# A change to a kernel

A Trainium2 kernel in Tile. Each change is traced through the code before it is run; then its result is given, and at the end why.

## The inputs

From the reference program:

~~~python
D_MODEL = 1024
BATCH = 1
SEQ = 512
DEPTH = 1
GRID_W = 64
CTX_LEN = 256
RET_W = D_MODEL // 2
RET_HEADS = 4
RET_HEAD_DIM = RET_W // RET_HEADS
RET_CHUNK = 128
ROPE_BASE = 10000.0
ROPE_FREQS = RET_HEAD_DIM // 4
FNET_W = D_MODEL // 4
FNET_GROUPS = 4
FNET_GROUP_DIM = FNET_W // FNET_GROUPS
GMLP_W = D_MODEL // 4
GMLP_GROUPS = 4
GMLP_GROUP_DIM = GMLP_W // GMLP_GROUPS
GMLP_CHUNK = 128
N_BRANCH = 3
D_FF = 4 * D_MODEL
EPS = 1e-6
IN_W = 4 * RET_W + FNET_W + 2 * GMLP_W + N_BRANCH * D_MODEL
IN_SPLITS = (RET_W, 2 * RET_W, 3 * RET_W, 4 * RET_W, 4 * RET_W + FNET_W,
             4 * RET_W + FNET_W + GMLP_W, 4 * RET_W + FNET_W + 2 * GMLP_W)
kernel_name = "hybrid_retention_fourier_sgu_prefix_dit"
_first_inputs = setup_inputs
_narrow_inputs = setup_inputs
~~~

The reference program's inputs, by name, type and shape:

~~~text
x: float32 [1, 512, 1024]
c: float32 [1, 1024]
ctx: float32 [1, 256, 1024]
c_ctx: float32 [1024]
w_mod: float32 [1, 1024, 6144]
b_mod: float32 [1, 6144]
g_pre_mix: float32 [1, 1024]
g_post_mix: float32 [1, 1024]
g_pre_mlp: float32 [1, 1024]
g_post_mlp: float32 [1, 1024]
w_in: float32 [1, 1024, 5888]
ret_decay_logit: float32 [1, 2, 4]
sgu_w_s: float32 [1, 4, 128, 128]
sgu_b_s: float32 [1, 4, 128]
sgu_norm: float32 [1, 256]
w_branch_a: float32 [1, 512, 1024]
w_branch_b: float32 [1, 256, 1024]
w_branch_c: float32 [1, 256, 1024]
w_out: float32 [1, 1024, 1024]
w_up: float32 [1, 1024, 4096]
w_down: float32 [1, 4096, 1024]
~~~

## The kernel

This version passes the check below. Parts that the changes do not touch are left out, as marked.

~~~python
from contextlib import ExitStack
import numpy as np
import concourse.bass as bass
import concourse.tile as tile
from concourse import mybir
from concourse._compat import with_exitstack
F32 = mybir.dt.float32
F32R = mybir.dt.float32r
BF16 = mybir.dt.bfloat16
F16 = mybir.dt.float16
AF = mybir.ActivationFunctionType
ALU = mybir.AluOpType
AX = mybir.AxisListType
P = 128
D = 1024
KT = D // P
L = 512
LC = 256
H = 4
HD = 128
EPS = 1e-6
@with_exitstack
def kernel_body(ctx: ExitStack, tc: tile.TileContext, i: dict, out: bass.AP):
    nc = tc.nc
    V, S, PE, G = nc.vector, nc.scalar, nc.tensor, nc.gpsimd
    const = ctx.enter_context(tc.tile_pool(name="const", bufs=1))
    slot_pool = ctx.enter_context(tc.tile_pool(name="slots", bufs=28))
    aux_pool = ctx.enter_context(tc.tile_pool(name="aux", bufs=9))
    raw_pool = ctx.enter_context(tc.tile_pool(name="raw", bufs=3))
    hi_pool = ctx.enter_context(tc.tile_pool(name="whi", bufs=3))
    lo_pool = ctx.enter_context(tc.tile_pool(name="wlo", bufs=3))
    work = ctx.enter_context(tc.tile_pool(name="work", bufs=5))
    small = ctx.enter_context(tc.tile_pool(name="small", bufs=1))
    psum = ctx.enter_context(tc.tile_pool(name="psum", bufs=8, space=bass.MemoryType.PSUM))
    def slot(shape, dt, name):
        return slot_pool.tile(shape, dt, name=name, tag="s")
    def aux(shape, dt, name):
        return aux_pool.tile(shape, dt, name=name, tag="a")
    def bank(name="ps"):
        return psum.tile([P, 512], F32, name=name, tag="ps")
    def tmp(name, n=512):
        return work.tile([P, n], F32, name=name, tag="t")
    def f32(ap):
        return ap.bitcast(F32)
    ctx.enter_context(tc.manual_schedule(engines={mybir.EngineType.PE, mybir.EngineType.SP}))
    plan = ([("kq", k) for k in range(KT)] + [("u", 0), ("u", 1), ("vs", 0), ("vs", 1), ("f", 0), ("f", 1)]
            + [("gate", 0)] + [("v", a) for a in range(4)] + [("gate", 1)] + [("dft_l", a) for a in range(4)] + [("gate", 2)]
            + [("v", a) for a in range(4, 8)] + [("k", a) for a in range(4)])
    for h in range(H):
        plan += [("g", h), ("gate", 3 + 2 * h), ("gate", 4 + 2 * h)]
    for n in range(11, 24):
        plan += [("gate", n)] + ([("out", n - 16)] if 16 <= n < 20 else [])
    plan += [("abc", m) for m in range(KT)] + [("out", m) for m in range(4, KT)]
    plan += [("upr", k) for k in range(KT)] + [("up", KT + m) for m in range(KT)]
    for q in range(1, 4):
        plan += [("down", KT * (q - 1) + m) for m in range(KT)]
        plan += [("up", KT * (q + 1) + m) for m in range(KT)] if q < 3 else []
    plan += [("down", 24 + m) for m in range(KT)]
    index = {key: n for n, key in enumerate(plan)}
    place = {("out", m): aux for m in range(4)}
    place[("out", 7)] = slot
    place.update({("upr", k): aux if 2 <= k <= 5 else slot for k in range(KT)})
    place.update({("down", 24 + m): slot for m in range(6)})
    source = {"kq": "w_kq", "u": "w_u", "vs": "w_vs", "f": "w_f", "gate": "w_gate", "v": "w_v", "dft_l": "dft_l",
              "k": "w_k", "g": "w_g", "out": "w_out", "abc": "w_abc", "upr": "w_up0", "up": "w_up", "down": "w_down"}
    ready = {}
    fetched = [0]
    latest = [None]
    def fetch(later=False):
        key = plan[fetched[0]]
        fetched[0] += 1
        where = place.get(key)
        size = 516 if key[0] == "dft_l" else 1024
        raw = raw_pool.tile([P, size], F32, name="raw", tag="raw")
        nc.sync.dma_start(out=raw, in_=i[source[key[0]]][{"v": key[1] % 4, "up": key[1] - KT}.get(key[0], key[1])])
        hi = where([P, 1024], F32R, "rhi") if where else hi_pool.tile([P, size], F32R, name="whi", tag="whi")
        with tc.high_priority(offset=30):
            S.activation(out=hi, in_=raw, func=AF.Copy)
        lo = where([P, 1024], F32R, "rlo") if where else lo_pool.tile([P, size], F32R, name="wlo", tag="wlo")
        ready[key] = (hi, lo)
        rest = lambda: V.tensor_tensor(out=lo, in0=raw, in1=f32(hi), op=ALU.subtract)
        if later:
            return rest
        with tc.high_priority(offset=30):
            return rest()
    def prefetch(kind, n):
        while fetched[0] <= index[kind, n]:
            fetch()
    def chunk(kind, n, ahead=2):
        key = (kind, n)
        while fetched[0] < min(len(plan), index[key] + 1 + ahead):
            fetch()
        return ready.pop(key)
    def split(dst_hi, dst_lo, src):
        S.activation(out=dst_hi, in_=src, func=AF.Copy)
        V.tensor_tensor(out=dst_lo, in0=src, in1=f32(dst_hi), op=ALU.subtract)
    def mm3(ps, w, x, first, last):
        PE.matmul(ps, w[0], x[0], start=first, stop=False)
        PE.matmul(ps, w[0], x[1], start=False, stop=False)
        latest[0] = PE.matmul(ps, w[1], x[0], start=False, stop=last)
    def hl(t, sl=slice(None)):
        return t[:, 0, sl], t[:, 1, sl]
    def product(ps, w, xs_, sl=slice(None)):
        for k in range(KT):
            ks = slice(128 * k, 128 * k + 128)
            mm3(ps, (w[0][:, ks], w[1][:, ks]), hl(xs_[k], sl), k == 0, k == KT - 1)
    xs, wmod1 = [], []
    def load_x(a):
        t = slot([P, 2, L], F32, "x")
        nc.sync.dma_start(out=t, in_=i["xT"][:, 2 * a:2 * a + 2, :])
        xs.append(t)
    def xk(k):
        return xs[k // 2][:, k % 2, :]
    def load_wmod1(k, j):
        if j == 1:
            wmod1.append({})
        wmod1[k][j] = slot([P, D], F32, "wmod1")
        nc.sync.dma_start(out=wmod1[k][j], in_=i["w_modT"][j, k])
    ones_r = const.tile([P, P], F32R, name="ones")
    G.memset(f32(ones_r), 1.0)
    ones = f32(ones_r)
    eps_c = const.tile([P, 1], F32, name="eps_c")
    G.memset(eps_c, EPS)
    eps_h = const.tile([P, 1], F32, name="eps_h")
    G.memset(eps_h, -0.5 * EPS)
    probe = const.tile([P, 1], F32, name="probe")
    prologue = tc.manual_schedule(engines={mybir.EngineType.DVE, mybir.EngineType.Activation, mybir.EngineType.Pool})
    prologue.__enter__()
    c8 = aux([8, 2 * P + KT], F32, "c8")
    nc.scalar.dma_start(out=c8, in_=i["c"])
    c8, sel = c8[:, 0:2 * P].rearrange("a (j p) -> a j p", j=2), c8[:, 2 * P:]
    vecs = const.tile([P, 10, KT], F32, name="vecs")
    nc.gpsimd.dma_start(out=vecs, in_=i["vecs"])
    xl = small.tile([P, 8], F32, name="xl")
    nc.gpsimd.dma_start(out=xl, in_=i["logit"])
    G_PRE, G_POST, G_PRE2, G_POST2 = range(6, 10)
    for a in range(4):
# ... lines 138 to 140 left out
    def keep_warm(n):
        ps = bank("warm")
        for _ in range(n):
            PE.matmul(ps, ones, ones.unsqueeze(1).broadcast_to([P, 4, P]), start=True, stop=True)
    s8 = aux([8, 2, P], F32, "s8")
    def silu8():
        S.activation(out=s8, in_=c8, func=AF.Sigmoid)
        V.tensor_tensor(out=s8, in0=s8, in1=c8, op=ALU.mult)
    def spread(j):
        pbs = [bank(), bank()]
        for k in range(KT):
            PE.matmul(pbs[k // 4][:, 128 * (k % 4):128 * (k % 4) + 128], sel[:, k:k + 1].broadcast_to([KT, P]), s8[:, j],
                      start=True, stop=True)
        return pbs
    def keep(dst, pbs, hhs=range(2)):
        for hh in hhs:
            S.copy(out=dst[:, 512 * hh:512 * hh + 512], in_=pbs[hh])
    def rstd(sums, n, size, r, between=None):
        step = size // len(sums)
        r0, w, a = tmp("r0", size), tmp("w", size), tmp("a", size)
        cuts = [slice(step * e, step * e + step) for e in range(len(sums))]
        for sl, ss in zip(cuts, sums):
            S.activation(out=r0[:, sl], in_=ss, func=AF.Abs_reciprocal_sqrt, scale=1.0 / n, bias=eps_c)
            if between:
                S.activation(out=w[:, sl], in_=ss, func=AF.Identity, scale=-0.5 / n, bias=eps_h)
            else:
                V.tensor_scalar(out=w[:, sl], in0=ss, scalar1=-0.5 / n, scalar2=-0.5 * EPS, op0=ALU.mult, op1=ALU.add)
        for sl in cuts:
            S.activation(out=a[:, sl], in_=r0[:, sl], func=AF.Square)
        if between:
            between()
        for sl in cuts:
            V.tensor_tensor(out=a[:, sl], in0=a[:, sl], in1=w[:, sl], op=ALU.mult)
        for sl in cuts:
            V.scalar_tensor_tensor(out=r[:, sl], in0=a[:, sl], scalar=1.5, in1=r0[:, sl], op0=ALU.add, op1=ALU.mult)
    cb = const.tile([P, D], F32, name="cb")
    mod = const.tile([P, 6, KT], F32, name="mod")
    modc = const.tile([P, 2, KT], F32, name="modc")
    gs1 = const.tile([P, KT], F32, name="gs1")
    gs1c = const.tile([P, KT], F32, name="gs1c")
    def matvec(wt, cvec, bias_col, dst_col, keep=False):
        prod = work.tile([P, D], BF16, name="prod", tag="t") if keep else wt
        return V.tensor_tensor_reduce(out=prod, in0=wt, in1=cvec, scale=1.0, scalar=bias_col,
                               op0=ALU.mult, op1=ALU.add, accum_out=dst_col)
    def scale_col(dst, sc, g):
        V.scalar_tensor_tensor(out=dst, in0=sc, scalar=1.0, in1=g, op0=ALU.add, op1=ALU.mult)
    def scaled(xr, x, gs, r):
        V.scalar_tensor_tensor(out=xr, in0=x, scalar=gs, in1=r, op0=ALU.mult, op1=ALU.mult)
    def shifted(hi, lo, xr, sh):
        S.activation(out=hi, in_=xr, func=AF.Identity, bias=sh)
        return lambda: V.scalar_tensor_tensor(out=lo, in0=xr, scalar=sh, in1=f32(hi), op0=ALU.add, op1=ALU.subtract)
    def matvec1(k, j):
        matvec(wmod1[k][j], cb, vecs[:, j, k:k + 1], mod[:, j, k:k + 1], keep=True)
        if j == 1:
            scale_col(gs1[:, k:k + 1], mod[:, 1, k:k + 1], vecs[:, G_PRE, k:k + 1])
    S.activation(out=probe, in_=eps_c, func=AF.Sigmoid)
    ssx = [bank("ssx")[:, 0:256] for _ in range(2)]
    def x_squares(a):
        sq = aux([P, 2, L], F32, "sq")
        if a < 3:
            S.activation(out=sq[:, 0], in_=xs[a][:, 0], func=AF.Square)
            V.tensor_tensor(out=sq[:, 1], in0=xs[a][:, 1], in1=xs[a][:, 1], op=ALU.mult)
        else:
            S.activation(out=sq, in_=xs[a], func=AF.Square)
        V.tensor_tensor(out=sq[:, 0], in0=sq[:, 0], in1=sq[:, 1], op=ALU.add)
        for e in range(2):
            PE.matmul(ssx[e], ones, sq[:, 0, 256 * e:256 * e + 256], start=a == 0, stop=a == 3)
    keep_warm(3)
    silu8()
    pbs = spread(0)
    x_squares(0)
    S.activation(out=probe, in_=eps_c, func=AF.Abs_reciprocal_sqrt)
# ... lines 213 to 216 left out
    matvec1(0, 1)
    rx = aux([P, L], F32, "rx")
    rstd(ssx, D, L, rx, lambda: matvec1(0, 0))
    ccb = aux([P, D], F32, "ccb")
    pbc = spread(1)
    keep_warm(3)
    hs = []
    def scale_x(k, parts=1):
        xr = tmp("xr")
        for e in range(parts):
            sl = slice(L // parts * e, L // parts * (e + 1))
            scaled(xr[:, sl], xk(k)[:, sl], gs1[:, k:k + 1], rx[:, sl])
        return xr
    def make_h(k, xr, parts=1):
        h = slot([P, 2, L], F32R, "h")
        hs.append(h)
        cuts = [slice(L // parts * e, L // parts * (e + 1)) for e in range(parts)]
        rests = [shifted(h[:, 0, sl], h[:, 1, sl], xr[:, sl], mod[:, 0, k:k + 1]) for sl in cuts]
        return lambda: [rest() for rest in rests]
    lg = const.tile([P, 8], F32, name="lg")
    lgn = const.tile([P, 8], F32, name="lgn")
    def log_sigmoid():
        ax, y, z, z2, pp = (small.tile([P, 8], F32, name=f"ls{n}", tag=f"v{n}") for n in range(5))
        G.tensor_scalar(out=ax, in0=xl, scalar1=-1.0, scalar2=None, op0=ALU.mult)
        V.tensor_tensor(out=ax, in0=ax, in1=xl, op=ALU.max)
        yield
        S.activation(out=y, in_=ax, func=AF.Exp, scale=-1.0)
        yield
        V.tensor_scalar(out=z, in0=y, scalar1=2.0, scalar2=None, op0=ALU.add)
        V.reciprocal(out=z, in_=z)
        G.tensor_tensor(out=z, in0=z, in1=y, op=ALU.mult)
        G.tensor_tensor(out=z2, in0=z, in1=z, op=ALU.mult)
        G.tensor_scalar(out=pp, in0=z2, scalar1=1.0 / 23.0, scalar2=None, op0=ALU.mult)
        for n in range(21, 1, -2):
            G.tensor_scalar(out=pp, in0=pp, scalar1=1.0 / n, scalar2=None, op0=ALU.add)
            G.tensor_tensor(out=pp, in0=pp, in1=z2, op=ALU.mult)
        G.tensor_scalar(out=pp, in0=pp, scalar1=1.0, scalar2=None, op0=ALU.add)
        G.tensor_tensor(out=pp, in0=pp, in1=z, op=ALU.mult)
        G.tensor_scalar(out=pp, in0=pp, scalar1=-2.0, scalar2=None, op0=ALU.mult)
        G.tensor_scalar(out=xl, in0=xl, scalar1=0.0, scalar2=None, op0=ALU.min)
        G.tensor_tensor(out=lg, in0=xl, in1=pp, op=ALU.add)
        G.tensor_scalar(out=lgn, in0=lg, scalar1=-1.0, scalar2=None, op0=ALU.mult)
# ... lines 259 to 263 left out
    xr = scale_x(0, 2)
# ... lines 265 to 300 left out
    def background(n=1):
        for _ in range(n):
            if bg:
                j, k = bg.pop(0)
                t = raw_pool.tile([P, D], F32, name="wmod2", tag="wmod2", bufs=2)
                load = nc.gpsimd.dma_start(out=t, in_=i["w_modT"][j, k])
                tc.add_manual_dep(load.ins, latest[0].ins.name,
                                  mybir.DependencyInfo(mybir.DependencyClass.Sync, mybir.DependencyReason.DATA))
                loaded.append((t, j, k))
            if len(loaded) > 1 or (loaded and not bg):
                t, j, k = loaded.pop(0)
                matvec(t, cb, vecs[:, j, k:k + 1], mod[:, j, k:k + 1])
    kq_rot = [None] * H
    def rope(n):
        if n < H:
            kq_rot[n] = slot([P, 2, L], F32, "kq")
        table, dst, ps = (tabk, tabq)[n // H], kq_rot[n % H][:, n // H], kq[n]
        b = tmp("rb")
        with tc.high_priority(offset=60):
            V.tensor_tensor(out=dst, in0=ps, in1=table[:, 0], op=ALU.mult)
        S.copy(out=b[0:64], in_=ps[64:128])
        S.copy(out=b[64:128], in_=ps[0:64])
        V.tensor_tensor(out=b, in0=b, in1=table[:, 1], op=ALU.mult)
        V.tensor_tensor(out=dst, in0=dst, in1=b, op=ALU.add)
    hcs, xcs = [], []
    def context_matvec(k):
        with tc.issue_after(last_split.ins):
            for j in range(2):
                matvec(wmod1[k][j], ccb, vecs[:, j, k:k + 1], modc[:, j, k:k + 1])
        scale_col(gs1c[:, k:k + 1], modc[:, 1, k:k + 1], vecs[:, G_PRE, k:k + 1])
    def context_load():
        for a in range(2):
            t = aux([P, 4, LC], F32, "xc")
            nc.sync.dma_start(out=t, in_=i["ctxT"][:, 4 * a:4 * a + 4, :])
            xcs.append(t)
        acc = tmp("sqc_sum").rearrange("p (a c) -> p a c", a=2)
        for a in range(2):
            sq = aux([P, 4, LC], F32, "sqc")
            S.activation(out=sq, in_=xcs[a], func=AF.Square)
            V.tensor_tensor(out=sq[:, 0:2], in0=sq[:, 0:2], in1=sq[:, 2:4], op=ALU.add)
            V.tensor_tensor(out=acc[:, a], in0=sq[:, 0], in1=sq[:, 1], op=ALU.add)
        return acc
    rc = aux([P, LC], F32, "rc")
    def context_rstd(acc):
        ssc = bank()
        for a in range(2):
            PE.matmul(ssc[:, 0:LC], ones, acc[:, a], start=a == 0, stop=a == 1)
        rstd([ssc[:, 0:LC]], D, LC, rc)
    def context_h(k):
        xr = tmp("xrc", LC)
        scaled(xr, xcs[k // 4][:, k % 4], gs1c[:, k:k + 1], rc)
        if k % 2 == 0:
            t = slot([P, 2, 2, LC], F32R, "hc")
            hcs.extend([t[:, 0], t[:, 1]])
        shifted(hcs[k][:, 0], hcs[k][:, 1], xr, modc[:, 0, k:k + 1])()
    ug = slot([P, 2, L], F32, "ug")
    def u_proj(j):
        ps = bank()
        product(ps, chunk("u", j), hs)
        S.activation(out=ug[:, j], in_=ps, func=AF.Gelu_apprx_tanh)
# ... lines 361 to 382 left out
    def f_proj(j):
        ps = bank()
        product(ps, chunk("f", j), hs)
        t = slot([P, 2, L], F32R, "fT")
        split(t[:, 0], t[:, 1], ps)
        fT.append(t)
    gsil = {}
    def g_proj(h):
        ps = bank()
        product(ps, chunk("g", h), hs)
        if h % 2 == 0:
            gsil[h // 2] = slot([P, 2, L], F32, "gsil")
        dst = gsil[h // 2][:, h % 2]
        S.activation(out=dst, in_=ps, func=AF.Sigmoid)
        V.tensor_tensor(out=dst, in0=dst, in1=ps, op=ALU.mult)
    gates = {}
    def gate(n):
        ps = bank()
        product(ps, chunk("gate", n), hs)
        if n % 2 == 0:
            gates[n] = slot([P, 2, L], F32, "gate")
        S.activation(out=gates[n - n % 2][:, n % 2], in_=ps, func=AF.Sigmoid)
    sguT = []
    gn = const.tile([P, 2], F32, name="gn")
    bsb = aux([P, 2, P], F32, "bsb")
    def sgu_prepare():
# ... lines 409 to 416 left out
        S.activation(out=sq, in_=vg3, func=AF.Square)
        ss, w, r0, a = (small.tile([P, 16], F32, name=f"sv{n}", tag=f"v{n}") for n in range(4))
        V.tensor_reduce(out=ss, in_=sq, axis=AX.X, op=ALU.add)
        V.tensor_scalar(out=w, in0=ss, scalar1=-0.5 / 64, scalar2=-0.5 * EPS, op0=ALU.mult, op1=ALU.add)
        S.activation(out=r0, in_=ss, func=AF.Abs_reciprocal_sqrt, scale=1.0 / 64, bias=eps_c)
        V.tensor_tensor(out=a, in0=r0, in1=r0, op=ALU.mult)
        V.tensor_tensor(out=a, in0=a, in1=w, op=ALU.mult)
        V.scalar_tensor_tensor(out=r0, in0=a, scalar=1.5, in1=r0, op0=ALU.add, op1=ALU.mult)
        V.tensor_tensor(out=vg3, in0=vg3, in1=r0.unsqueeze(2).broadcast_to([P, 16, 64]), op=ALU.mult)
# ... lines 426 to 451 left out
    def fourier_load():
        dc = tmp("dc")
        nc.sync.dma_start(out=dc, in_=i["dft_c"])
        split(dch[:, 0], dch[:, 1], dc)
# ... lines 456 to 476 left out
        S.copy(out=b, in_=pb)
# ... lines 478 to 489 left out
    v_tok = [slot([P, 2, 512], F32, "v") for _ in range(2)]
    def token_rows(kind, first, hh, pss, a):
        w = chunk(kind, first + a)
        for kk in range(2):
            k = 2 * a + kk
            sl = slice(512 * kk, 512 * kk + 512)
            for t, ps in enumerate(pss):
                mm3(ps, hl(hh[k], slice(128 * t, 128 * t + 128)), (w[0][:, sl], w[1][:, sl]), k == 0, k == KT - 1)
    posd = small.tile([P, 2, 2, 1], F32, name="posd")
    def context_weights():
        nc.sync.dma_start(out=posd.rearrange("p a b c -> p (a b c)"), in_=i["pos_state"])
        ws = small.tile([P, 2, 2, 4], F32, name="wstate")
        V.tensor_tensor(out=ws, in0=posd.broadcast_to([P, 2, 2, 4]),
                        in1=lg.rearrange("p (d h) -> p d h", d=2).unsqueeze(1).broadcast_to([P, 2, 2, 4]), op=ALU.mult)
        S.activation(out=ws, in_=ws, func=AF.Exp)
        V.tensor_scalar(out=ws, in0=ws, scalar1=float(HD) ** -0.5, scalar2=None, op0=ALU.mult)
        return ws
    def context_states(ws, pk, pc):
        vct = aux([P, 2, 512], F32, "vc")
        for t in range(2):
            S.copy(out=vct[:, t], in_=pc[t])
        kws = [aux([P, 2, 512], F32, "kw") for _ in range(2)]
        for d in range(2):
            for t in range(2):
                V.tensor_tensor(out=kws[d][:, t].rearrange("p (h e) -> p h e", h=4),
                                in0=pk[t].rearrange("p (h e) -> p h e", h=4),
                                in1=ws[:, t, d].unsqueeze(2).broadcast_to([P, 4, P]), op=ALU.mult)
        return kws, vct
    def context_products(kws, vct):
        st = [slot([P, 2, 512], F32R, "state") for _ in range(2)]
        for d in range(2):
            ps = bank()
            for h in range(4):
                hsl = slice(128 * h, 128 * h + 128)
                for t in range(2):
                    PE.matmul(ps[:, hsl], kws[d][:, t, hsl], vct[:, t, hsl], start=t == 0, stop=t == 1)
            split(st[d][:, 0], st[d][:, 1], ps)
        return st
# ... lines 528 to 530 left out
    def ret_prepare(h):
        e = aux([P, 896], F32, "strip")
        V.tensor_scalar(out=e, in0=dpos, scalar1=lgn[:, 4 + h:5 + h], scalar2=None, op0=ALU.mult)
        V.scalar_tensor_tensor(out=e, in0=dpos, scalar=lg[:, h:h + 1], in1=e, op0=ALU.mult, op1=ALU.min)
        S.activation(out=e, in_=e, func=AF.Exp)
        parts = []
        for j in range(2):
            t = aux([P, 2, L], F32R, f"kqs{j}")
            split(t[:, 0], t[:, 1], kq_rot[h][:, j])
            parts.append(t)
        return e, parts[0], parts[1]
# ... lines 542 to 555 left out
    def ret_scores(h, strip, kT, qT):
        pT = []
        for s in range(4):
            ps = bank()
            mm3(ps, hl(kT, slice(128 * s, 128 * s + 128)), hl(qT), True, True)
            t = aux([P, 2, 512], F32R, "pT")
            d = tmp("pd")
            V.tensor_tensor(out=d, in0=ps, in1=strip[:, 384 - 128 * s:896 - 128 * s], op=ALU.mult)
            split(t[:, 0], t[:, 1], d)
            pT.append(t)
        return pT
    def ret_out(h, qdec, vh, pT):
        po = bank()
        hsl = slice(128 * h, 128 * h + 128)
        for d in range(2):
            mm3(po, hl(state[d], hsl), hl(qdec[d]), d == 0, False)
        for s in range(4):
            mm3(po, (vh[:, 0, s], vh[:, 1, s]), hl(pT[s]), False, s == 3)
        sq = tmp("osq")
        S.activation(out=sq, in_=po, func=AF.Square)
        parts = [work.tile([P, L], F32R, name="osqr", tag="t") for _ in range(2)]
        split(parts[0], parts[1], sq)
        return po, parts
    def ret_norm(h, po, sq):
        ss = bank()
        for n in range(2):
            PE.matmul(ss, ones_r, sq[n], start=n == 0, stop=n == 1)
        r = tmp("ro")
        rstd([ss], HD, L, r)
        V.tensor_tensor(out=r, in0=r, in1=po, op=ALU.mult)
        V.tensor_tensor(out=r, in0=r, in1=gsil[h // 2][:, h % 2], op=ALU.mult)
        t = slot([P, 2, L], F32R, "retT")
        split(t[:, 0], t[:, 1], r)
        retT.append(t)
    rope(0)
    rope(1)
# ... lines 592 to 615 left out
    for k in range(4):
        context_h(k)
    px = [bank() for _ in range(4)]
    for a in range(4):
        token_rows("v", 0, hs, px, a)
        if a == 1:
            wsh, vn = sgu_prepare()
    for t in range(4):
        S.copy(out=v_tok[t // 2][:, t % 2], in_=px[t])
    ptk = fourier_channels()
    nc.sync.dma_start(out=pos, in_=i["pos"])
    for k in range(4, 8):
        context_h(k)
# ... lines 629 to 632 left out
    gate(2)
    pc = [bank() for _ in range(2)]
    pk = [bank() for _ in range(2)]
    for a in range(4):
        token_rows("v", 4, hcs, pc, a)
# ... lines 638 to 640 left out
    kws, vct = context_states(ws, pk, pc)
    prev = None
    for h in range(H):
        pts = ret_scores(h, *dec)
        if h == 0:
# ... lines 646 to 648 left out
            ops = ret_prepare_out(0)
        else:
            g_proj(h)
            ret_norm(h - 1, *prev)
            gate(3 + 2 * h)
        background()
        prev = ret_out(h, *ops, pts)
        if h + 1 < H:
            dec = ret_prepare(h + 1)
        gate(4 + 2 * h)
        background()
        if h + 1 < H:
            ops = ret_prepare_out(h + 1)
    gate(11)
    ret_norm(3, *prev)
    background()
    for n in range(12, 24):
        gate(n)
        background(2 if n < 16 else 1)
    while len(bg) > 7 or len(loaded) > 1:
        background()
    gg1 = const.tile([P, KT], F32, name="gg1")
    gs2 = const.tile([P, KT], F32, name="gs2")
    gg2 = const.tile([P, KT], F32, name="gg2")
    V.tensor_tensor(out=gg1, in0=mod[:, 2], in1=vecs[:, G_POST], op=ALU.mult)
    scale_col(gs2, mod[:, 4], vecs[:, G_PRE2])
    branch_in = retT + fourT + sguT
    merged = []
    for m in range(KT):
        w = chunk("abc", m)
        pss = [bank() for _ in range(3)]
        for k in (4, 5, 6, 7, 0, 1, 2, 3):
            b = 0 if k < 4 else (1 if k < 6 else 2)
            sl = slice(128 * k, 128 * k + 128)
            mm3(pss[b], (w[0][:, sl], w[1][:, sl]), hl(branch_in[k]), k in (0, 4, 6), k in (3, 5, 7))
        acc = []
        for b in (1, 2, 0):
            n = 8 * b + m
            t = tmp(f"mg{b}")
            V.tensor_tensor(out=t, in0=pss[b], in1=gates[n - n % 2][:, n % 2], op=ALU.mult)
            acc.append(t)
            if b != 1:
                V.tensor_tensor(out=acc[0], in0=acc[0], in1=t, op=ALU.add)
        t = slot([P, 2, L], F32R, "merged")
        split(t[:, 0], t[:, 1], acc[0])
        merged.append(t)
    HT = L // 2
    halves = [slice(0, HT), slice(HT, L)]
    def add_squares(acc, src, first):
        if first:
            S.activation(out=acc, in_=src, func=AF.Square)
        else:
            q = work.tile([P, 2, HT], F32, name="sqh", tag="t")
            with tc.high_priority(offset=150):
                S.activation(out=q, in_=src, func=AF.Square)
                V.tensor_tensor(out=acc, in0=acc, in1=q, op=ALU.add)
    def total(acc):
        ps = bank()
        with tc.high_priority(offset=150):
            V.tensor_tensor(out=acc[:, 0], in0=acc[:, 0], in1=acc[:, 1], op=ALU.add)
        PE.matmul(ps[:, 0:HT], ones, acc[:, 0], start=True, stop=True)
        return ps[:, 0:HT]
    def over(r, n):
        return r.unsqueeze(1).broadcast_to([P, n, HT])
    xs.clear()
    for a in range(4):
        load_x(a)
    wo = {}
    ys = {}
    sums = [aux([P, 2, 2, HT], F32, "sums") for _ in range(2)]
    h2 = [slot([P, 2, L], F32R, "h2") for _ in range(KT)]
    def out_proj(half, m):
        if half == 0:
            wo[m] = chunk("out", m)
        if m % 4 == 0:
            ys[half, m // 4] = slot([P, 4, HT], F32, "y")
        ps = bank()
        product(ps[:, 0:HT], wo[m], merged, halves[half])
        y = ys[half, m // 4]
        S.activation(out=y[:, m % 4], in_=ps[:, 0:HT], func=AF.Copy)
        if m % 2 == 1:
            add_squares(sums[half][:, 0], y[:, m % 4 - 1:m % 4 + 1], m == 1)
            for n in (m - 1, m):
                S.activation(out=y[:, n % 4], in_=y[:, n % 4], func=AF.Copy, scale=gg1[:, n:n + 1])
    def mix_residual(half):
        r = tmp("ry", HT)
        rstd([total(sums[half][:, 0])], D, HT, r)
        for a in range(4):
            y = ys[half, a // 2]
            x = xs[a][:, :, halves[half]]
            if a % 2 == 0:
                V.tensor_tensor(out=y, in0=y, in1=over(r, 4), op=ALU.mult)
            V.tensor_tensor(out=x, in0=x, in1=y[:, 2 * (a % 2):2 * (a % 2) + 2], op=ALU.add)
            add_squares(sums[half][:, 1], x, a == 0)
    def mlp_input(half):
        r = tmp("rx2", HT)
        rstd([total(sums[half][:, 1])], D, HT, r)
        for m in range(KT):
            if m % 2 == 0:
                pair = work.tile([P, 2, HT], F32, name="xr2", tag="t")
            xr = pair[:, m % 2]
            scaled(xr, xk(m)[:, halves[half]], gs2[:, m:m + 1], r)
            last_lo[0] = shifted(h2[m][:, 0, halves[half]], h2[m][:, 1, halves[half]], xr, mod[:, 3, m:m + 1])()
    hidden = {}
    def activate(n, sl, ps):
        r = tmp("relu", sl.stop - sl.start)
        S.activation(out=r, in_=ps, func=AF.Relu)
        S.activation(out=r, in_=r, func=AF.Square)
        split(hidden[n][:, 0, sl], hidden[n][:, 1, sl], r)
    def up(q, m):
        n = KT * q + m
        w = chunk("up", n)
        hidden[n] = (aux if q % 2 else slot)([P, 2, L], F32R, "a2")
        ps = bank()
        product(ps, w, h2)
        activate(n, slice(0, L), ps)
    last_lo = [None]
    wu = []
    pus = {}
    def up_first(half, k):
        if half == 0:
            wu.append(chunk("upr", k, min(3, 7 - k)))
        if k == 0:
            pus[half] = [bank("pu") for _ in range(4)]
        w = wu[k]
        x = hl(h2[k], halves[half])
        parts = ((0, 0), (1, 0), (0, 1))
        for m, (a, b) in ([(m, p) for p in parts for m in range(KT)] if k == 0 else
                          [(m, p) for m in range(KT) for p in parts]):
            ps = pus[half][m // 2][:, HT * (m % 2):HT * (m % 2) + HT]
            latest[0] = PE.matmul(ps, w[a][:, 128 * m:128 * m + 128], x[b],
                                  start=k == 0 and (a, b) == parts[0] and m % 2 == 0,
                                  stop=k == KT - 1 and (a, b) == parts[2], skip_group_check=True)
    def up_first_done(half):
        for m in range(KT):
            if half == 0:
                hidden[m] = slot([P, 2, L], F32R, "a2")
            activate(m, halves[half], pus[half][m // 2][:, HT * (m % 2):HT * (m % 2) + HT])
    for m in range(KT):
        out_proj(0, m)
    out_proj(1, 0)
    mix_residual(0)
    for m in range(1, 6):
        out_proj(1, m)
        prefetch("upr", min(m, 4))
    mlp_input(0)
    for m in range(6, 8):
        out_proj(1, m)
    up_first(0, 0)
    up_first(0, 1)
    mix_residual(1)
    for k in range(2, 7):
        up_first(0, k)
    mlp_input(1)
    up_first(0, 7)
    up_first_done(0)
    for k in range(KT):
        up_first(1, k)
        with tc.issue_after(last_lo[0].ins):
            prefetch("up", KT + min(k // 2, 2))
    up_first_done(1)
    y2 = [slot([P, 2, L], F32, "y2") for _ in range(4)]
    def yk(m):
        return y2[m // 2][:, m % 2]
    def down(q, m):
        ps = bank()
        product(ps, chunk("down", KT * q + m), [hidden[KT * q + k] for k in range(KT)])
        if q == 0:
            S.copy(out=yk(m), in_=ps)
        else:
            V.tensor_tensor(out=yk(m), in0=yk(m), in1=ps, op=ALU.add)
    for m in range(KT):
        up(1, m)
        background()
    V.tensor_tensor(out=gg2, in0=mod[:, 5], in1=vecs[:, G_POST2], op=ALU.mult)
    for q in range(1, 4):
        for m in range(KT):
            down(q - 1, m)
        if q < 3:
            for m in range(KT):
                up(q + 1, m)
    wd = {}
    last_squares = []
    sums2 = aux([P, 2, 2, HT], F32, "sums2")
    def last_down(half, m):
        if half == 0:
            wd[m] = chunk("down", 24 + m)
        ps = bank()
        product(ps[:, 0:HT], wd[m], [hidden[24 + k] for k in range(KT)], halves[half])
        y = yk(m)[:, halves[half]]
        V.tensor_tensor(out=y, in0=y, in1=ps[:, 0:HT], op=ALU.add)
        if half == 1 and m >= 6:
            q = tmp("sql", HT)
            S.activation(out=q, in_=y, func=AF.Square)
            last_squares.append(q)
            S.activation(out=y, in_=y, func=AF.Copy, scale=gg2[:, m:m + 1])
        elif m % 2 == 1:
            y = y2[m // 2]
            add_squares(sums2[:, half], y[:, :, halves[half]], m == 1)
            for e in range(2):
                S.activation(out=y[:, e, halves[half]], in_=y[:, e, halves[half]], func=AF.Copy,
                             scale=gg2[:, m - 1 + e:m + e])
    def finish(half, ss):
        r = tmp("ry2", HT)
        rstd([ss], D, HT, r)
        for a in range(4):
            y, x = y2[a][:, :, halves[half]], xs[a][:, :, halves[half]]
            V.tensor_tensor(out=y, in0=y, in1=over(r, 2), op=ALU.mult)
            (G if half == 1 and a % 2 == 0 else V).tensor_tensor(out=x, in0=x, in1=y, op=ALU.add)
            nc.sync.dma_start(out=out[:, 2 * a:2 * a + 2, halves[half]], in_=x)
    for m in range(KT):
        last_down(0, m)
    last_down(1, 0)
    finish(0, total(sums2[:, 0]))
    for m in range(1, 7):
        last_down(1, m)
    ss = bank()[:, 0:HT]
    V.tensor_tensor(out=sums2[:, 1, 0], in0=sums2[:, 1, 0], in1=sums2[:, 1, 1], op=ALU.add)
    V.tensor_tensor(out=sums2[:, 1, 0], in0=sums2[:, 1, 0], in1=last_squares[0], op=ALU.add)
    last_down(1, 7)
    PE.matmul(ss, ones, sums2[:, 1, 0], start=True, stop=False)
    PE.matmul(ss, ones, last_squares[1], start=False, stop=True)
    finish(1, ss)
def _tiles(w):
    kt, m = w.shape[0] // P, w.shape[1] // P
    return np.ascontiguousarray(w.reshape(kt, P, m, P).transpose(2, 1, 0, 3)).reshape(m, P, kt * P)
def _rows(w, per):
    kt, m = w.shape[0] // P, w.shape[1]
    return np.ascontiguousarray(w.reshape(kt // per, per, P, m).transpose(0, 2, 1, 3)).reshape(kt // per, P, per * m)
def _constants():
    f8 = np.float64
    t = np.arange(L)
    freqs = (10000.0 ** (-np.arange(32, dtype=f8) / 32)).astype(np.float32)
    ang = np.concatenate([(t // 64).astype(np.float32)[None] * freqs[:, None],
                          (t % 64).astype(np.float32)[None] * freqs[:, None]], axis=0).astype(f8)
    cos, sin = np.cos(ang), np.sin(ang)
    base = np.stack([np.concatenate([cos, cos]), np.concatenate([-sin, sin])], axis=1)
    rope = np.stack([base * HD ** -0.5, base], axis=1).astype(np.float32)
    b = 2 * np.pi * (np.outer(np.arange(64), np.arange(33)) % 64) / 64
    dft_c = np.zeros((2, P, 2, P))
    for g in range(4):
        row, col = slice(64 * (g % 2), 64 * (g % 2) + 64), slice(4 + 31 * g, 35 + 31 * g)
        dft_c[g // 2, row, 0, g], dft_c[g // 2, row, 1, g] = np.cos(b[:, 0]), np.cos(b[:, 32])
        dft_c[g // 2, row, 0, col], dft_c[g // 2, row, 1, col] = np.cos(b[:, 1:32]), np.sin(b[:, 1:32])
    dft_c = dft_c.transpose(1, 0, 2, 3).reshape(P, 512)
    al = 2 * np.pi * (np.outer(t, np.arange(258)) % L) / L
    sc = 1.0 / np.sqrt(L * 64.0)
    dft_l = np.concatenate([np.cos(al) * sc, np.sin(al) * sc], axis=1).reshape(4, P, 516)
    p = np.arange(P)[:, None]
    pos = np.concatenate([np.arange(896)[None] - 384 - p, np.broadcast_to(np.concatenate([t + 1, L - t]), (P, 2 * L))], axis=1)
    s = p + 128 * np.arange(2)[None]
    pos_state = np.stack([LC - 1 - s, s], axis=2).reshape(P, 4)
    out = dict(rope=rope, dft_c=dft_c, dft_l=dft_l, pos_state=pos_state)
    out = {k: np.ascontiguousarray(v, dtype=np.float32) for k, v in out.items()}
    out["pos"] = pos.astype(np.float16)
    return out
def _fourier_rows(w):
    g, c = np.arange(4)[:, None], np.arange(1, 32)[None]
    return w[np.concatenate([64 * np.arange(4), (64 * g + c).ravel(), 64 * np.arange(4) + 32, (64 * g + 64 - c).ravel()])]
def _layout(a):
    def cols(v):
        return v.reshape(-1, KT, P).transpose(2, 0, 1)
# ... lines 911 to 913 left out
    arr = {
        "c": np.concatenate([a["c"].reshape(8, P), a["c_ctx"].reshape(8, P), np.eye(8, dtype=np.float32)], axis=1),
        "logit": np.broadcast_to(a["ret_decay_logit"].reshape(1, 8), (P, 8)),
        "xT": a["x"][0].T.reshape(KT, P, L).transpose(1, 0, 2),
        "ctxT": a["ctx"][0].T.reshape(KT, P, LC).transpose(1, 0, 2),
        "vecs": np.concatenate([cols(a["b_mod"][0])] + [cols(a[n][0]) for n in
                               ("g_pre_mix", "g_post_mix", "g_pre_mlp", "g_post_mlp")], axis=1),
        "g_norm": a["sgu_norm"][0].reshape(2, P).T,
        "w_modT": a["w_mod"][0].T.reshape(6, KT, P, D),
        "w_kq": _rows(np.concatenate([k, q], axis=1), 1),
        "w_v": _rows(v, 2),
        "w_k": _rows(k, 2),
        "w_vs": _rows(vs, 4),
        "w_g": _tiles(g), "w_f": _tiles(f), "w_u": _tiles(u), "w_gate": _tiles(gt),
        "w_sT": a["sgu_w_s"][0].transpose(2, 0, 1).reshape(P, 4 * P),
        "b_s": np.repeat(a["sgu_b_s"][0].reshape(2, 2, P).transpose(1, 0, 2), 64, axis=0),
        "w_abc": _tiles(np.concatenate([a["w_branch_a"][0], _fourier_rows(a["w_branch_b"][0]), a["w_branch_c"][0]], axis=0)),
        "w_out": _tiles(a["w_out"][0]),
        "w_up0": _rows(a["w_up"][0][:, :D], 1),
        "w_up": _tiles(a["w_up"][0][:, D:]),
        "w_down": np.concatenate([_tiles(a["w_down"][0][D * n:D * n + D]) for n in range(4)]),
    }
    arr.update(_constants())
    return {n: np.ascontiguousarray(v) for n, v in arr.items()}
def kernel(**inputs):
    import concourse.bacc as _bacc
    from concourse.bass_utils import run_bass_kernel_spmd as _run
    arr = _layout({n: np.asarray(v) for n, v in inputs.items()})
    nc = _bacc.Bacc("TRN2", target_bir_lowering=False, num_devices=1)
    aps = {n: nc.dram_tensor(f"in_{n}", v.shape, mybir.dt.from_np(v.dtype), kind="ExternalInput").ap()
           for n, v in arr.items()}
    out = nc.dram_tensor("out_y", (P, KT, L), F32, kind="ExternalOutput").ap()
    with tile.TileContext(nc) as tc:
        kernel_body(tc, aps, out)
    r = _run(nc, [{f"in_{n}": v for n, v in arr.items()}], core_ids=[0])
# ... lines 949 to 951 left out
~~~

## The check

Each version is built for the chip and then run in the instruction-level simulator with its race detector on. The run must end, and the outputs must be finite and agree with the reference within bounds. A version can fail by a data race, a semaphore race, a deadlock, NaN or inf, wrong values, a read of memory that it has not written, or a refusal by the build. The simulator fills memory that was never written with NaN and refuses most reads of bytes that still belong to an earlier tile. Tile gives a tile its slot at its first write; tiles of one tag take their slots in the order in which the code first writes them, while other ready work may be reordered; a deadlock over slots is found when the kernel is built.

## Change 1, to the kernel above

~~~diff
--- before.py
+++ after.py
@@ -51,18 +51,13 @@
     for n in range(11, 24):
         plan += [("gate", n)] + ([("out", n - 16)] if 16 <= n < 20 else [])
     plan += [("abc", m) for m in range(KT)] + [("out", m) for m in range(4, KT)]
-    plan += [("upr", k) for k in range(KT)] + [("up", KT + m) for m in range(KT)]
-    for q in range(1, 4):
-        plan += [("down", KT * (q - 1) + m) for m in range(KT)]
-        plan += [("up", KT * (q + 1) + m) for m in range(KT)] if q < 3 else []
-    plan += [("down", 24 + m) for m in range(KT)]
+    plan += [("upa", u) for u in range(KT)] + [("down", m) for m in range(4 * KT)]
     index = {key: n for n, key in enumerate(plan)}
     place = {("out", m): aux for m in range(4)}
     place[("out", 7)] = slot
-    place.update({("upr", k): aux if 2 <= k <= 5 else slot for k in range(KT)})
     place.update({("down", 24 + m): slot for m in range(6)})
     source = {"kq": "w_kq", "u": "w_u", "vs": "w_vs", "f": "w_f", "gate": "w_gate", "v": "w_v", "dft_l": "dft_l",
-              "k": "w_k", "g": "w_g", "out": "w_out", "abc": "w_abc", "upr": "w_up0", "up": "w_up", "down": "w_down"}
+              "k": "w_k", "g": "w_g", "out": "w_out", "abc": "w_abc", "upa": "w_up", "down": "w_down"}
     ready = {}
     fetched = [0]
     latest = [None]
@@ -72,7 +67,7 @@
         where = place.get(key)
         size = 516 if key[0] == "dft_l" else 1024
         raw = raw_pool.tile([P, size], F32, name="raw", tag="raw")
-        nc.sync.dma_start(out=raw, in_=i[source[key[0]]][{"v": key[1] % 4, "up": key[1] - KT}.get(key[0], key[1])])
+        nc.sync.dma_start(out=raw, in_=i[source[key[0]]][{"v": key[1] % 4, "upa": 2 * key[1]}.get(key[0], key[1])])
         hi = where([P, 1024], F32R, "rhi") if where else hi_pool.tile([P, size], F32R, name="whi", tag="whi")
         with tc.high_priority(offset=30):
             S.activation(out=hi, in_=raw, func=AF.Copy)
@@ -103,7 +98,9 @@
     def product(ps, w, xs_, sl=slice(None)):
         for k in range(KT):
             ks = slice(128 * k, 128 * k + 128)
-            mm3(ps, (w[0][:, ks], w[1][:, ks]), hl(xs_[k], sl), k == 0, k == KT - 1)
+            x = xs_[k]
+            x = (x[0][:, sl], x[1][:, sl]) if isinstance(x, tuple) else hl(x, sl)
+            mm3(ps, (w[0][:, ks], w[1][:, ks]), x, k == 0, k == KT - 1)
     xs, wmod1 = [], []
     def load_x(a):
         t = slot([P, 2, L], F32, "x")
@@ -716,7 +713,6 @@
     wo = {}
     ys = {}
     sums = [aux([P, 2, 2, HT], F32, "sums") for _ in range(2)]
-    h2 = [slot([P, 2, L], F32R, "h2") for _ in range(KT)]
     def out_proj(half, m):
         if half == 0:
             wo[m] = chunk("out", m)
@@ -740,93 +736,194 @@
                 V.tensor_tensor(out=y, in0=y, in1=over(r, 4), op=ALU.mult)
             V.tensor_tensor(out=x, in0=x, in1=y[:, 2 * (a % 2):2 * (a % 2) + 2], op=ALU.add)
             add_squares(sums[half][:, 1], x, a == 0)
+    full, parts = {}, {}
+    def in_parts(name, src, where):
+        hi, lo = where([P, 4, HT], F32R, "bhi"), where([P, 4, HT], F32R, "blo")
+        S.activation(out=hi, in_=src, func=AF.Copy)
+        V.tensor_tensor(out=lo, in0=src, in1=f32(hi), op=ALU.subtract)
+        parts[name] = (hi, lo)
     def mlp_input(half):
         r = tmp("rx2", HT)
         rstd([total(sums[half][:, 1])], D, HT, r)
-        for m in range(KT):
-            if m % 2 == 0:
-                pair = work.tile([P, 2, HT], F32, name="xr2", tag="t")
-            xr = pair[:, m % 2]
-            scaled(xr, xk(m)[:, halves[half]], gs2[:, m:m + 1], r)
-            last_lo[0] = shifted(h2[m][:, 0, halves[half]], h2[m][:, 1, halves[half]], xr, mod[:, 3, m:m + 1])()
-    hidden = {}
-    def activate(n, sl, ps):
-        r = tmp("relu", sl.stop - sl.start)
-        S.activation(out=r, in_=ps, func=AF.Relu)
-        S.activation(out=r, in_=r, func=AF.Square)
-        split(hidden[n][:, 0, sl], hidden[n][:, 1, sl], r)
-    def up(q, m):
-        n = KT * q + m
-        w = chunk("up", n)
-        hidden[n] = (aux if q % 2 else slot)([P, 2, L], F32R, "a2")
-        ps = bank()
-        product(ps, w, h2)
-        activate(n, slice(0, L), ps)
-    last_lo = [None]
-    wu = []
-    pus = {}
-    def up_first(half, k):
-        if half == 0:
-            wu.append(chunk("upr", k, min(3, 7 - k)))
-        if k == 0:
-            pus[half] = [bank("pu") for _ in range(4)]
-        w = wu[k]
-        x = hl(h2[k], halves[half])
-        parts = ((0, 0), (1, 0), (0, 1))
-        for m, (a, b) in ([(m, p) for p in parts for m in range(KT)] if k == 0 else
-                          [(m, p) for m in range(KT) for p in parts]):
-            ps = pus[half][m // 2][:, HT * (m % 2):HT * (m % 2) + HT]
-            latest[0] = PE.matmul(ps, w[a][:, 128 * m:128 * m + 128], x[b],
-                                  start=k == 0 and (a, b) == parts[0] and m % 2 == 0,
-                                  stop=k == KT - 1 and (a, b) == parts[2], skip_group_check=True)
-    def up_first_done(half):
-        for m in range(KT):
+        for j in range(2):
+            b = full[j, half] = slot([P, 4, HT], F32, "h2")
+            for m in range(4 * j, 4 * j + 4):
+                if m % 2 == 0:
+                    pair = work.tile([P, 2, HT], F32, name="xr2", tag="t")
+                xr = pair[:, m % 2]
+                scaled(xr, xk(m)[:, halves[half]], gs2[:, m:m + 1], r)
+                S.activation(out=b[:, m % 4], in_=xr, func=AF.Identity, bias=mod[:, 3, m:m + 1])
             if half == 0:
-                hidden[m] = slot([P, 2, L], F32R, "a2")
-            activate(m, halves[half], pus[half][m // 2][:, HT * (m % 2):HT * (m % 2) + HT])
+                in_parts(("B11", "B21")[j], b, slot)
+    def mlp_sums():
+        b11, b12, b21, b22 = full[0, 0], full[0, 1], full[1, 0], full[1, 1]
+        n2 = slot([P, 4, HT], F32, "n2")
+        V.tensor_tensor(out=b11, in0=b11, in1=b12, op=ALU.subtract)
+        V.scalar_tensor_tensor(out=n2, in0=b11, scalar=-1.0, in1=b22, op0=ALU.mult, op1=ALU.subtract)
+        in_parts("T2", n2, aux)
+        V.tensor_tensor(out=b12, in0=b22, in1=b12, op=ALU.subtract)
+        in_parts("T3", b12, aux)
+        in_parts("T1", b11, aux)
+        V.scalar_tensor_tensor(out=b21, in0=n2, scalar=-1.0, in1=b21, op0=ALU.mult, op1=ALU.subtract)
+        in_parts("T4", b21, aux)
+        in_parts("B22", b22, slot)
+    raw_hidden, hidden = {}, {}
+    weights = {}
+    def unit_weights(u):
+        w1, w2 = i["w_up"][2 * u], i["w_up"][2 * u + 1]
+        lower, upper = slice(0, 512), slice(512, 1024)
+        r1 = raw_pool.tile([P, D], F32, name="r1", tag="raw")
+        nc.sync.dma_start(out=r1, in_=w1)
+        r2 = raw_pool.tile([P, D], F32, name="r2", tag="raw")
+        nc.sync.dma_start(out=r2, in_=w2)
+        yield
+        if (u, "a") not in weights:
+            a = hi_pool.tile([P, D], F32R, name="whi", tag="whi"), lo_pool.tile([P, D], F32R, name="wlo", tag="wlo")
+            with tc.high_priority(offset=30):
+                split(*a, r1)
+            weights[u, "a"] = a
+        nc.gpsimd.dma_start(out=r2[:, lower], in_=w2[:, upper], accum_op=ALU.add)
+        yield
+        x = raw_pool.tile([P, 512], F32, name="s2", tag="wmod2", bufs=2)
+        with tc.high_priority(offset=30):
+            V.tensor_tensor(out=x, in0=r2[:, lower], in1=r1[:, lower], op=ALU.add)
+        nc.gpsimd.dma_start(out=r1[:, lower], in_=w2[:, lower], accum_op=ALU.add)
+        yield
+        b = hi_pool.tile([P, D], F32R, name="whi", tag="whi"), lo_pool.tile([P, D], F32R, name="wlo", tag="wlo")
+        with tc.high_priority(offset=30):
+            split(b[0][:, lower], b[1][:, lower], x)
+            split(b[0][:, upper], b[1][:, upper], r1[:, lower])
+        weights[u, "b"] = b
+        nc.gpsimd.dma_start(out=x, in_=w1[:, upper], accum_op=ALU.add)
+        yield
+        c = hi_pool.tile([P, D], F32R, name="whi", tag="whi"), lo_pool.tile([P, D], F32R, name="wlo", tag="wlo")
+        with tc.high_priority(offset=30):
+            split(*c, r2)
+        weights[u, "c"] = c
+        yield
+        d = hi_pool.tile([P, D], F32R, name="whi", tag="whi"), lo_pool.tile([P, D], F32R, name="wlo", tag="wlo")
+        with tc.high_priority(offset=30):
+            split(d[0][:, lower], d[1][:, lower], x)
+        weights[u, "d"] = d
+        yield
+    steps_of = {}
+    def prepare(u, n):
+        if u is None:
+            return
+        if u not in steps_of:
+            steps_of[u] = [unit_weights(u), 0]
+        while steps_of[u][1] < n:
+            next(steps_of[u][0])
+            steps_of[u][1] += 1
+    def seventh(ps, u, w, upper, x, first=False):
+        hi, lo = weights[u, w]
+        for k in range(4):
+            ks = slice(512 * upper + 128 * k, 512 * upper + 128 * k + 128)
+            for n, (a, b) in enumerate(((hi, 0), (hi, 1), (lo, 0))):
+                latest[0] = PE.matmul(ps, a[:, ks], parts[x][b][:, k], start=first and k == 0 and n == 0,
+                                      stop=k == 3 and n == 2, skip_group_check=True)
+    chain = {}
+    urgent = dict(offset=100)
+    N1, N2 = halves
+    def unit_first(u):
+        if u not in chain:
+            chain[u] = bank("chain")[:, 0:HT]
+        t = raw_hidden[u] = slot([P, 2, L], F32, "ru")
+        seventh(chain[u], u, "a", 0, "B11", True)
+        with tc.high_priority(**urgent):
+            S.copy(out=t[:, 0, N1], in_=chain[u])
+        p2 = bank()[:, 0:HT]
+        seventh(p2, u, "a", 1, "B21", True)
+        with tc.high_priority(**urgent):
+            V.tensor_tensor(out=t[:, 0, N1], in0=t[:, 0, N1], in1=p2, op=ALU.add)
+    def unit_rest(u):
+        t, ch = raw_hidden[u], chain[u]
+        following = None if u in (7, 11, 15) else u + 1
+        side = bank()[:, 0:HT]
+        prepare(following, 1)
+        seventh(ch, u, "b", 0, "T2")
+        with tc.high_priority(**urgent):
+            S.activation(out=t[:, 1, N1], in_=ch, func=AF.Copy, scale=-1.0)
+        seventh(side, u, "b", 1, "T3", True)
+        with tc.high_priority(**urgent):
+            S.activation(out=t[:, 1, N2], in_=side, func=AF.Copy, scale=-1.0)
+        prepare(following, 3)
+        seventh(ch, u, "c", 0, "T1")
+        with tc.high_priority(**urgent):
+            V.tensor_tensor(out=t[:, 1, N2], in0=t[:, 1, N2], in1=ch, op=ALU.subtract)
+        seventh(side, u, "c", 1, "T4")
+        with tc.high_priority(**urgent):
+            V.tensor_tensor(out=t[:, 1, N1], in0=t[:, 1, N1], in1=side, op=ALU.subtract)
+        prepare(following, 5)
+        seventh(ch, u, "d", 0, "B22")
+        with tc.high_priority(**urgent):
+            S.copy(out=t[:, 0, N2], in_=ch)
+        prepare(following, 6)
+        V.scalar_tensor_tensor(out=t, in0=t, scalar=0.0, in1=t, op0=ALU.max, op1=ALU.mult)
+    def split_hidden(u):
+        t = raw_hidden.pop(u)
+        hi, lo = slot([P, 2, L], F32R, "ahi"), slot([P, 2, L], F32R, "alo")
+        split(hi, lo, t)
+        for e in range(2):
+            hidden[2 * u + e] = (hi[:, e], lo[:, e])
     for m in range(KT):
         out_proj(0, m)
     out_proj(1, 0)
     mix_residual(0)
     for m in range(1, 6):
         out_proj(1, m)
-        prefetch("upr", min(m, 4))
     mlp_input(0)
     for m in range(6, 8):
         out_proj(1, m)
-    up_first(0, 0)
-    up_first(0, 1)
+    def early(pair):
+        ps = bank("chain")
+        for u in (2 * pair, 2 * pair + 1):
+            weights[u, "a"] = chunk("upa", u, min(2, 7 - u))
+            chain[u] = ps[:, halves[u % 2]]
+            t = raw_hidden[u] = slot([P, 2, L], F32, "ru")
+            seventh(chain[u], u, "a", 0, "B11", u % 2 == 0)
+        for u in (2 * pair, 2 * pair + 1):
+            p2 = bank()[:, 0:HT]
+            seventh(p2, u, "a", 1, "B21", True)
+            t = raw_hidden[u][:, 0, N1]
+            S.copy(out=t, in_=chain[u])
+            V.tensor_tensor(out=t, in0=t, in1=p2, op=ALU.add)
+    early(0)
     mix_residual(1)
-    for k in range(2, 7):
-        up_first(0, k)
+    early(1)
     mlp_input(1)
-    up_first(0, 7)
-    up_first_done(0)
-    for k in range(KT):
-        up_first(1, k)
-        with tc.issue_after(last_lo[0].ins):
-            prefetch("up", KT + min(k // 2, 2))
-    up_first_done(1)
+    early(2)
+    early(3)
+    mlp_sums()
+    prepare(0, 6)
+    for u in range(KT):
+        unit_rest(u)
+        if u < 4:
+            split_hidden(u)
+        background()
     y2 = [slot([P, 2, L], F32, "y2") for _ in range(4)]
     def yk(m):
         return y2[m // 2][:, m % 2]
     def down(q, m):
         ps = bank()
-        product(ps, chunk("down", KT * q + m), [hidden[KT * q + k] for k in range(KT)])
+        product(ps, chunk("down", KT * q + m, min(2, 7 - m)), [hidden[KT * q + k] for k in range(KT)])
         if q == 0:
             S.copy(out=yk(m), in_=ps)
         else:
             V.tensor_tensor(out=yk(m), in0=yk(m), in1=ps, op=ALU.add)
-    for m in range(KT):
-        up(1, m)
-        background()
     V.tensor_tensor(out=gg2, in0=mod[:, 5], in1=vecs[:, G_POST2], op=ALU.mult)
-    for q in range(1, 4):
+    for q in range(3):
         for m in range(KT):
-            down(q - 1, m)
-        if q < 3:
-            for m in range(KT):
-                up(q + 1, m)
+            down(q, m)
+            if q < 2 and m >= 4:
+                prepare(8 + 4 * q, m - 3)
+                if m == 7:
+                    prepare(8 + 4 * q, 6)
+        for u in range(4 * q + 4, 4 * q + 8):
+            split_hidden(u)
+            if q < 2:
+                unit_first(u + 4)
+                unit_rest(u + 4)
     wd = {}
     last_squares = []
     sums2 = aux([P, 2, 2, HT], F32, "sums2")
@@ -929,8 +1026,7 @@
         "b_s": np.repeat(a["sgu_b_s"][0].reshape(2, 2, P).transpose(1, 0, 2), 64, axis=0),
         "w_abc": _tiles(np.concatenate([a["w_branch_a"][0], _fourier_rows(a["w_branch_b"][0]), a["w_branch_c"][0]], axis=0)),
         "w_out": _tiles(a["w_out"][0]),
-        "w_up0": _rows(a["w_up"][0][:, :D], 1),
-        "w_up": _tiles(a["w_up"][0][:, D:]),
+        "w_up": _tiles(a["w_up"][0]),
         "w_down": np.concatenate([_tiles(a["w_down"][0][D * n:D * n + D]) for n in range(4)]),
     }
     arr.update(_constants())
~~~

### Trace

Step 1, the diff in order.
- Plan: `upr`/`up` become `upa` 0..7, then all `down`; `upr` placement removed, so `upa` uses tags whi/wlo.
- `fetch`: `upa` reads `w_up[2u]`.
- `product`: accepts tuples of hi and lo.
- `h2` list removed. `mlp_input` fills `full[j, half]` [P,4,HT]; `in_parts` makes B11, B21, B22 in "s" and T1..T4 in "a".
- `unit_weights`: r1, r2 (raw), x (wmod2), whi/wlo a..d, accumulating DMAs from gpsimd.
- `seventh`, `unit_first`, `unit_rest`, `early`: chain, p2 and side banks (tag ps).
- `split_hidden`: ahi, alo in "s".
- `down`: shorter lookahead, new loop order.
- Layout: one `w_up` of 32 tiles.

Step 2, algebra. Write w1 = (A, B), w2 = (C, E) by K halves. Then a = (A, B); r2 = (C+E, E); x = C+E+A; r1 lower = A+C; d = x+B. From `mlp_sums`: T1 = B11-B12, T2 = B12-B11-B22, T3 = B22-B12, T4 = -T2-B21 = B11-B12+B22-B21.
Is each output right?
- Top left: A·B11 + B·B21, direct.
- U2 = A·B11 + (A+C+E)·T2. Bottom left is -U2 - (A+C)·T3 - E·T4. A terms: -B11-T2-T3 = -B11-B12+B11+B22-B22+B12 = 0. C: -T2-T3 = B11. E: -T2-T4 = B21. Correct.
- Bottom right: -(A+C)·T3 - U2 - (C+E)·T1. A: 0. C: B11-T1 = B12. E: -T2-T1 = B22. Correct.
- Top right: U2 + (C+E)·T1 + (A+B+C+E)·B22. A: B11+T2+B22 = B12. B: B22. C and E: T2+T1+B22 = 0. Correct.

The plus signs in the DMAs agree with the negated copies (`scale=-1.0`). The last `scalar_tensor_tensor` gives max(t,0)·t, the squared relu.

Step 3, do the in-place updates spoil a value still needed? B11 and B21 are split inside `mlp_input(0)`, before `mlp_sums` overwrites b11 and b21. b12 is overwritten after `b11 - b12`; n2 reads the difference and b22; b22 is never written again. Tile orders these accesses.

Step 4, written-bits. In `early(0)`, u=0 starts with start=True and clears the bits of the whole 2 KiB bank; u=1 writes columns 256..511 with start=False. The Trainium skill (PSUM page) says such a matmul overwrites where bits are clear, and PE order here is manual. No later start falls in that bank: p2 and side have their own. `unit_rest(0)` accumulates onto set bits. Units 8..15 have `unit_first` with True on a fresh bank. Four chain banks leave four for rotation. A copy of chain[0] beside writes to chain[1]'s half is serialized per bank by Tile.

Step 5, accumulating DMAs. Could the first load or a reader be overtaken? `r2[:, lower]` is written by sync, then by gpsimd with accumulate: write after write, so a semaphore wait is set. The `a` split and the sum into x read r1 before `r1[:, lower]` is accumulated; `split(b[0][:, lower]...)` reads x before its accumulate; d reads after it. The DMA page requires gpsimd for accumulation and a wait on earlier DMAs to the same bytes; both hold. Each destination element is named once, F32 to F32.

Step 6, tag "s", 28 slots.
- Before `mlp_input(0)`: merged 8, x 4, y 4 at most, out7 2 = 18; plus 6 = 24; ru0, ru1 = 26. After the `out_proj` and `mix_residual(1)` releases: x 4, full 2, B 4, ru 4 = 14.
- After `mlp_sums` peaks: x 4, full 4, B11/B21 4, ru 8, n2, B22 2 = 23.
- Unit loop: x 4, B 6, ru 8 = 18; four splits add one each: 22; y2 makes 26.
- `down(0)` frees 8: 18. Each of u=4..7 adds two (split, ru freed) plus the next ru, net 2: 26. The q=1 trip is the same.
- After q=2: x 4, y2 4, hidden 8 = 16; twelve slots for `down` 24..29 give exactly 28. B tiles ended with `unit_rest(15)`. It fits.

Step 7, tag "a", 9 slots. `sums` end with `mlp_input(1)`; T tiles take 8; sums2 makes 9. Fits.

Step 8, whi/wlo, 3 slots. out4..6 hold them until `out_proj(1, 6)`. upa0 waits for (1,4), upa1 for (1,5), upa2 for (1,6), all earlier on PE than `early(0)`. In `early(0)`, u=1 fetches upa3, whose slot waits for u=0's upper product, later in the code: a cycle? That product needs only upa0 and B21, so it runs. In the unit loop the order is b0 c0 d0 b1 c1 d1, each reusing its predecessor of the same letter. For unit 8: down5, down6, down7 yield to a8, b8, c8; d8 waits for a8, freed by `unit_first(8)`, which does not need d8. a9 takes b8's slot, c9 d8's, d9 waits for `unit_first(9)`. No cycle.

Step 9, raw, 3 slots. At `down(0,4)` r1(8), r2(8) are issued, then raw of down7. They take the slots of 4, 5, 6, whose splits need only earlier whi slots. r1(9) follows down7, r2(9) follows r1(8), released by b8. SP order is consistent.

Step 10, wmod2, 2 slots. One `background` tile is pending at entry and its matvec is traced only after `unit_rest(0)`. x0 takes the other slot; x1 waits for x0, freed by d0, which needs no matvec. The next load t1 waits for the pending matvec and for the last PE of unit 0; neither needs t1. x2 follows x1 likewise. Eight calls remain in the loop, as in the removed `up(1, m)` loop, so mod[:, 5] is complete before gg2.

Step 11, names and indices. `(u, "a")` exists for 0..7 from `early`, for 8..15 from `unit_weights`. `following` is None at 7, 11, 15; units 8 and 12 are prepared by `prepare(8 + 4 * q, 6)`. hidden[2u+e] is filled for 0..7, 8..15, 16..23, 24..31 before each `down` group. Only d's lower half is written and only it is read. Tuple operands are [P, L], sliced properly. `_tiles(w_up)` has 32 tiles, indices up to 31. VectorE instructions take at most one PSUM input.

Step 12, precision. The seven-product form adds cancellation of a few fp32 roundings, and every operand keeps its hi/lo split, so the error should remain near fp32. The omitted lines of `_layout` prepare other arrays as far as the printed `w_up` line shows.

Step 13, weighing. No fault was followed to a failure. The riskiest new access is the accumulate into `x` and `r1[:, lower]` after their reads, closed by Tile's dependencies around `nc.gpsimd.dma_start(... accum_op=ALU.add)`; next comes the exact 28 slots, closed by the end of B11/B21/B22 at unit 15. The forecast is a pass.

Verdict before the run: it passes the check (chance of passing: 80 in 100).

### Result

The version passed the check. It also gave the right result on a Trainium2 chip.

## Why change 1 passed

A near version deadlocked:

~~~text
DeadlockException: Deadlock detected!
Tile whi_4980 (needed by I-4982, InstActivation from kernel.py::90) is waiting for a slot of tag 'whi' (without tag= or offset=, a tile's tag is its name) of pool 'whi' (bufs=3); all of that tag's slots are held by whi_4922, whi_4956, whi_4963.
Tile raw_5036 (needed by I-5037, InstDMACopy from kernel.py::70) is waiting for a slot of tag 'raw' (without tag= or offset=, a tile's tag is its name) of pool 'raw' (bufs=3); all of that tag's slots are held by raw_4992, raw_4998, raw_5004.
If the tiles on a line above must be live at the same time, raise bufs= for their tag or give some of them another tag.
[cut]
~~~

From that version to this one:

~~~diff
--- before.py
+++ after.py
@@ -768,5 +768,4 @@
         in_parts("T4", b21, aux)
         in_parts("B22", b22, slot)
-    NU = 16
     raw_hidden, hidden = {}, {}
     weights = {}
@@ -810,5 +809,5 @@
     steps_of = {}
     def prepare(u, n):
-        if u >= NU:
+        if u is None:
             return
         if u not in steps_of:
@@ -840,6 +839,7 @@
     def unit_rest(u):
         t, ch = raw_hidden[u], chain[u]
+        following = None if u in (7, 11, 15) else u + 1
         side = bank()[:, 0:HT]
-        prepare(u + 1, 1)
+        prepare(following, 1)
         seventh(ch, u, "b", 0, "T2")
         with tc.high_priority(**urgent):
@@ -848,5 +848,5 @@
         with tc.high_priority(**urgent):
             S.activation(out=t[:, 1, N2], in_=side, func=AF.Copy, scale=-1.0)
-        prepare(u + 1, 3)
+        prepare(following, 3)
         seventh(ch, u, "c", 0, "T1")
         with tc.high_priority(**urgent):
@@ -855,9 +855,9 @@
         with tc.high_priority(**urgent):
             V.tensor_tensor(out=t[:, 1, N1], in0=t[:, 1, N1], in1=side, op=ALU.subtract)
-        prepare(u + 1, 5)
+        prepare(following, 5)
         seventh(ch, u, "d", 0, "B22")
         with tc.high_priority(**urgent):
             S.copy(out=t[:, 0, N2], in_=ch)
-        prepare(u + 1, 6)
+        prepare(following, 6)
         V.scalar_tensor_tensor(out=t, in0=t, scalar=0.0, in1=t, op0=ALU.max, op1=ALU.mult)
     def split_hidden(u):
@@ -918,4 +918,6 @@
             if q < 2 and m >= 4:
                 prepare(8 + 4 * q, m - 3)
+                if m == 7:
+                    prepare(8 + 4 * q, 6)
         for u in range(4 * q + 4, 4 * q + 8):
             split_hidden(u)
~~~

The rule, from the code and the deadlock message, is that slots of one tag go out in first-write order while PE runs in written order. Tag `whi` has `bufs=3`, and each unit needs four tiles: a, b, c, d. So d of a unit from 8 on can only follow the release of that unit's a, by `unit_first(u)`.

Near version: `prepare(u + 1, 6)` in `unit_rest(7)` split all of unit 8 before `down(0, 0)`. a8, b8 and c8 filled the three slots. d8 waited for `unit_first(8)`, which stands on PE behind eight `down(0, m)`, whose weights come after d8 in tag order. The message fits: `whi_4980`, needed by an activation, waits on three held `whi` tiles. The three `raw` holders are likely the loads of down 0 to 2, and `raw_5036` that of down 3.

This version has `following = None if u in (7, 11, 15) else u + 1`, and starts unit 8 at `down(0, 4)`. Down 5, 6 and 7 yield their slots to a8, b8 and c8. d8 comes with `prepare(8 + 4 * q, 6)` at `m == 7`, after which `unit_first(8)` is the next PE work and needs only a8. Unit 12 behind `down(1, m)` follows the same pattern; its near-version failure was not run.

The trace in hindsight. The forecast was right. Step 8 decided it: "d8 waits for a8, freed by `unit_first(8)`, which does not need d8", with step 11 giving `following` as None at 7, 11 and 15. It did not spell out that preparing unit 8 before `down(0, 0)` would close a cycle. Recounts agree: tag s reaches 26 in the unit trips and 28 at the end, tag a stays within 9, and eight `background()` calls serve at most seven loads. Step 12 leaned partly on left-out `_layout` lines and judged precision without a figure; the simulator pass settles the values there, and the reported chip result agrees.

To carry over. When weight preparation is moved ahead across a loop that shares its pool tag, count the tiles taken before the first PE reader that frees one, and check that this reader does not stand behind work whose own tiles come later in the tag.
